# A change to a kernel

A Trainium2 kernel in raw Bass. Each change is traced through the code before it is run; then its result is given, and at the end why.

## The inputs

From the reference program:

~~~python
D_MODEL = 1024
BATCH = 1
SEQ = 256
DEPTH = 1
HEAD_DIM = 64
HEADS_DIFF = 4
HEADS_MOBA = 8
N_HEADS_TOTAL = HEADS_DIFF + HEADS_MOBA
DIFF_WIDTH = HEADS_DIFF * 2 * HEAD_DIM
MOBA_WIDTH = HEADS_MOBA * HEAD_DIM
MIX_WIDTH = DIFF_WIDTH + MOBA_WIDTH
IN_PROJ_WIDTH = 3 * MIX_WIDTH
DIFF_Q_BLOCK = 128
MOBA_BLOCK = 256
MOBA_TOPK = 3
MOBA_Q_CHUNK = 16
NUM_BUCKETS = 32
MAX_DISTANCE = 2048
N_GROUPS = 4
EXPERTS_PER_GROUP = 8
N_EXPERTS = N_GROUPS * EXPERTS_PER_GROUP
EXPERTS_PER_TOKEN = 2
EXPERT_HIDDEN = 256
DISPATCH_CHUNK = 256
RMS_EPS = 1e-6
NEG_INF = -1e30
DEPTH_2 = 2
N_A = DEPTH_2 // 2
N_B = DEPTH_2 - N_A
EXPAND = 2
D_INNER = EXPAND * D_MODEL
SSM_HEAD_DIM = 64
SSM_HEADS = D_INNER // SSM_HEAD_DIM
HEADS_PER_GROUP = SSM_HEADS // N_GROUPS
D_STATE = 128
CONV_K = 4
CONV_DIM = D_INNER + 2 * N_GROUPS * D_STATE
IN_PROJ_DIM = 2 * D_INNER + 2 * N_GROUPS * D_STATE + SSM_HEADS
CHUNK = 128
DT_MIN = 0.001
DT_MAX = 0.1
SB_HEAD_DIM = 64
SB_BLOCK = 128
def setup_inputs(seed=0):
    out = dict(first_inputs(seed))
    for name, value in second_inputs(seed + 1).items():
        if name != "x":
            out[name + "_2"] = value
    return out
def setup_inputs(seed=0):
    import zlib
    import numpy as np
    out = dict(_drawn_inputs(seed))
    spreads = {}
    factors = {'lambda_q1': 8.0,
     'moba_q_g': 3.306,
     'moba_k_g': 3.092,
     'm_conv_b_2': 6.623,
     'm_D_2': 2.779,
     'kv_norm_2': 4.254,
     'k_norm_2': 8.0,
     's_norm_2': 4.474,
     'q_norm_2': 8.0,
     'ple_norm_2': 6.426}
    for name, (base, spread) in spreads.items():
        noise = np.random.default_rng([zlib.crc32(name.encode()), seed]).standard_normal(out[name].shape)
        drawn = base * np.exp(spread * noise) if base else spread * noise
        out[name] = __import__('jax').numpy.asarray(drawn.astype(out[name].dtype))
    for name, factor in factors.items():
        out[name] = (out[name] * factor).astype(out[name].dtype)
    return out
~~~

## The kernel

This version passes the check below. Parts that the changes do not touch are left out, as marked.

~~~python
import math
from contextlib import ExitStack
import numpy as np
import concourse.bass as bass
from concourse import mybir
F32 = mybir.dt.float32
R32 = mybir.dt.float32r
I32 = mybir.dt.int32
ALU = mybir.AluOpType
ACT = mybir.ActivationFunctionType
AX = mybir.AxisListType
P = 128
D = 1024
S = 256
TT = S // P
KT = D // P
HD = 64
DIFF_HEADS, MOBA_HEADS = 4, 8
UNITS = DIFF_HEADS + MOBA_HEADS
MAPS = 2 * DIFF_HEADS + MOBA_HEADS
BUCKETS, MAX_DISTANCE = 32, 2048
EXPERTS, GROUPS, PER_GROUP, HIDDEN = 32, 4, 8, 256
SLOTS = 32
QUAD = 4
QUADS = EXPERTS // QUAD
D_INNER, SSM_HEADS, CONV_K = 2048, 32, 4
CONV_TILES = 24
SB_HEADS = 16
# ... lines 29 to 31 left out
RING = 12
UNIT = 2048
UNITS_A = 16
# ... lines 35 to 37 left out
HT_HI_SLOT = 3
ARENA = 19776
# ... lines 40 to 52 left out
def constants():
    a, b = np.arange(P)[:, None], np.arange(P)[None, :]
    parts = {
        "ident": a == b, "tri_le": a <= b, "tri_lt": a < b, "flip": a + b == P - 1,
# ... lines 57 to 70 left out
def two_blocks(nc, d, out):
# ... lines 72 to 74 left out
    with ctx:
        def sb(name, shape, dt=F32):
            return ctx.enter_context(nc.sbuf_tensor(name, shape, dt))
# ... lines 78 to 80 left out
        sb("slab", [P, 16 + RING * UNIT + ARENA + KT * S])
# ... lines 82 to 84 left out
        ring, ring_r = twin("ring", [P, RING, UNIT], 0)
        arena, arena_r = twin("arena", [P, ARENA], RING * UNIT)
        hT, hT_lo = twin("hT", [P, KT, S], RING * UNIT + ARENA)
        hT_hi = ring_r[:, HT_HI_SLOT, :].rearrange("p (a b) -> p a b", a=KT)
# ... lines 89 to 95 stand in the diff
        ga = sb("ga", [P, KT])
        headp = sb("headp", [P, 3, SSM_HEADS])
        nlam = sb("nlam", [P, 1])
        ss = sb("ss", [P, 6, 2, TT])
        rs = sb("rs", [P, 6, TT])
        pbuf = sb("pbuf", [P, TT, 256])
        counts_i = sb("counts_i", [P, 2], I32)
        banks = [ctx.enter_context(nc.psum_tensor(f"bank{i}", [P, 512], F32)) for i in range(8)]
# ... lines 104 to 106 left out
        class Arena:
# ... lines 108 to 111 left out
            def twin(self, *dims):
# ... lines 113 to 115 left out
                return [self.view(a[:, self.at - n:self.at], dims) for a in (arena, arena_r)]
# ... lines 117 to 123 left out
        def over(ap, *dims):
            n = ap.shape[1]
            return ap.unsqueeze(2).to_broadcast([P, n, dims[0]])
        def repeat(ap, n):
            return ap.unsqueeze(1).to_broadcast([P, n, ap.shape[1]])
        def cols(ap, n):
# ... lines 130 to 136 stand in the diff
        v_a = A(TT, D)
        qT_a, kT_a = A(KT, S), A(KT, S)
        hank, hank_lo = A.twin(UNITS, 256)
        _, hank_hi = A.twin(UNITS, 256)
# ... lines 141 to 144 left out
        ssd, rsd = A(UNITS, TT), A(UNITS, TT)
        hss, hrs = A(TT, 8), A(TT, 8)
        lamv = A(4, 64)
        lame = A(2)
# ... lines 149 to 154 stand in the diff
        xg = M(KT, P)
        selwT_q = M(S)
        hpre = M(2, 512)
        sg = M(QUAD, 64)
        hid = M(QUAD, 64)
        dn = M(D)
        rl = M(TT, 36)
        gmx, gex, gsum, gidx = M(TT), M(TT, GROUPS), M(TT), M(TT)
        geq, gc = M(TT, GROUPS), M(TT, GROUPS)
# ... lines 164 to 169 left out
        extra = [arena[:, ARENA - (i + 1) * UNIT:ARENA - i * UNIT] for i in range(EXTRA - 1)]
        extra.append(hT.rearrange("p a b -> p (a b)"))
        B = Arena()
        xc, xc_r = B.twin(CONV_TILES, S)
# ... lines 174 to 181 left out
        dta, dtu, dtw, dtl, dtq, dtv = (cols(seg[:, 0, 64 * i:64 * i + 64], TT) for i in range(6))
# ... lines 183 to 205 left out
        wr = sb("wr", [P, KT, 36])
        wdt = sb("wdt", [P, KT, SSM_HEADS])
        bias_dram = nc.dram_tensor("bias_rows", (UNITS, 384), F32, kind="Internal").ap()
        hi_a, lo_a, hi_w, lo_w, hi_turned, lo_turned, turned2, hi_turned2, lo_turned2, yT_hi_ready, yT_lo_ready, tap_ready = map(
            sem, ("hi_a", "lo_a", "hi_w", "lo_w", "hi_turned", "lo_turned", "turned2", "hi_turned2", "lo_turned2",
                  "yT_hi_ready", "yT_lo_ready", "tap_ready"))
        hank_hi_ready, hank_lo_ready = map(sem, ("hank_hi_ready", "hank_lo_ready"))
        x_loaded, const_loaded, rows_loaded, small_loaded, lam_loaded = map(sem, (
# ... lines 214 to 219 left out
        used_a, used_e, used_b = map(sem, ("used_a", "used_e", "used_b"))
        act_step, dve_step, pool_step = map(sem, ("act_step", "dve_step", "pool_step"))
        gains_ps, gains_ready, lam_sum, lam_exp = map(sem, (
            "gains_ps", "gains_ready", "lam_sum", "lam_exp"))
        ss_ready, hn_ready, turn_ps, turned, x_ready = map(sem, (
# ... lines 225 to 229 left out
        router_ps, exp_in, exp_out, msel_ready, rank_ps, npass_ready = map(
            sem, ("router_ps", "exp_in", "exp_out", "msel_ready", "rank_ps", "npass_ready"))
# ... lines 232 to 280 left out
        assert len(units_a) == UNITS_A and len(units_b) == UNITS_B
# ... lines 282 to 285 left out
        def e_slot(j):
            return (UNITS_A + j) % RING
        def e_full(slot):
            return 16 * (1 + sum(a_slot(n) == slot for n in range(UNITS_A)))
        def e_view(j, odd):
            return extra[j] if odd and j < EXTRA else ring[:, e_slot(j), :]
        def a_slot(n):
            return 4 + (n % SHORT - UNITS_A % SHORT) % SHORT
        def b_slot(n):
            return (UNITS_A + n % SHORT) % RING
        def b_full(n):
            return full_b[n % SHORT], 16 * (n // SHORT + 1)
        SPLIT = [n for n in range(UNITS_B) if n not in (AT_PLE0 + 1, AT_PLE1 + 1)]
        H_KV, H_MOUT = SPLIT.index(AT_KV), SPLIT.index(AT_MOUT)
        H_PLE0, H_SOUT, H_PLE1 = SPLIT.index(AT_PLE0), SPLIT.index(AT_SOUT), SPLIT.index(AT_PLE1)
        class WeightsA:
            split, slot, used, hi_ready, lo_ready = range(UNITS_A), a_slot, used_a, hi_a, lo_a
            def full(n):
                return full_a[a_slot(n)], 16 * (n // SHORT + 1)
        class WeightsB:
            split, slot, used, hi_ready, lo_ready, full = SPLIT, b_slot, used_b, hi_w, lo_w, b_full
        def w_hi(h):
            return ring_r[:, HI_SLOTS[h % 4], :]
        def maps_of(u):
            return [2 * u, 2 * u + 1] if u < DIFF_HEADS else [u + DIFF_HEADS]
# ... lines 311 to 317 stand in the diff
        @block.sync
        def _(sp):
            xin = d["x"][0].rearrange("(t p) n -> t p n", p=P)
            for t in range(TT):
                sp.dma_start(x[:, t, :], xin[t]).then_inc(x_loaded, 16)
            sp.dma_start(cols(ring[:, a_slot(0), :], 4), units_a[0]).then_inc(full_a[a_slot(0)], 16)
            sp.dma_start(consts[:, :], d["consts"]).then_inc(const_loaded, 16)
            for name, n in (("dq", "diff_q_g"), ("dk", "diff_k_g"), ("mq", "moba_q_g"), ("mk", "moba_k_g"),
                            ("sq", "q_norm_2"), ("sk", "k_norm_2")):
                at = GAIN[name]
                sp.dma_start(cols(rows_a[at:at + 1, :], 2), bass.AP(d[n].tensor, 0, [[HD, 1], [0, 2], [1, HD]]))\
                  .then_inc(rows_loaded, 16)
            sp.dma_start(rows_a[GAIN["sub"]:GAIN["sub"] + 1, :], d["diff_sub_g"]).then_inc(rows_loaded, 16)
            for n in range(1, UNITS_A):
                if n == 2:
                    sp.dma_start(tab[0:BUCKETS, :], d["rel_bias"]).then_inc(tab_loaded, 16)
                    sp.dma_start(onehot[0:BUCKETS + 1, :], d["onehot"]).then_inc(tab_loaded, 16)
                    for i, m in enumerate(("lambda_q1", "lambda_k1", "lambda_q2", "lambda_k2")):
                        sp.dma_start(lamv[:, i, :], d[m].to_broadcast([P, HD])).then_inc(lam_loaded, 16)
                    sp.wait_ge(rows_loaded, 16 * ROW_LOADS)
                if n == 6:
                    sp.dma_start(pbuf[:, :, :], d["p_2"][0, 0].rearrange("(t p) n -> p t n", p=P)).then_inc(p_loaded, 16)
                    for i, m in enumerate(("m_dt_bias_2", "m_A_log_2", "m_D_2")):
# ... lines 341 to 351 stand in the diff
                if n == 8:
                    sp.wait_ge(u_ready, 1)
                    sp.dma_start(bias_dram, u_sb[0:UNITS, :]).then_inc(bias_moved, 16)
                if n == 10:
                    sp.wait_ge(bias_moved, 16)
                    sp.dma_start(hank, bass.AP(bias_dram.tensor, 0, [[1, P], [384, UNITS], [1, 256]]))\
                      .then_inc(bias_moved, 16)
                if n >= SHORT:
                    sp.wait_ge(used_a, n - SHORT + 1)
                sp.dma_start(cols(ring[:, a_slot(n), :], 4), units_a[n]).then_inc(full_a[a_slot(n)], 16)
            for j, (v, e) in enumerate(QUAD_UNITS):
                sp.wait_ge(used_a, UNITS_A - SHORT + j + 1 if j < SHORT else min(UNITS_A, UNITS_A - 4 + j - SHORT + 1))
                sp.dma_start(ring[:, e_slot(j), :], v[e]).then_inc(full_a[e_slot(j)], 16)
            for j, (v, e) in enumerate(QUAD_UNITS):
# ... lines 366 to 372 stand in the diff
                  .then_inc(full_x[j] if j < EXTRA else full_a[e_slot(j)], 16)
            sp.wait_ge(npass_ready, 1)
            npass = sp.value_load(counts_i[0:1, 0:1], min_val=1, max_val=S // SLOTS)
            first_free = sp.value_load(counts_i[0:1, 1:2], min_val=QUADS * RING - RING + 1,
                                       max_val=S // SLOTS * QUADS * RING)
            with sp.Fori(1, npass * (QUADS // 2)) as pair:
                for odd in range(2):
                    for j, (v, e) in enumerate(QUAD_UNITS):
                        ago = 2 if j < EXTRA else 1
                        sp.wait_ge(used_e, pair * (2 * RING) + ((odd - ago) * RING + j + 1))
                        src = v[bass.ds((pair % (QUADS // 2)) * (2 * QUAD) + (odd * QUAD + e), 1)]
                        sp.dma_start(e_view(j, odd), src.rearrange("e p n -> (e p) n"))\
                          .then_inc(full_x[j] if odd and j < EXTRA else full_a[e_slot(j)], 16)
            for n in range(UNITS_B):
                if n < SHORT:
                    sp.wait_ge(used_e, first_free + n)
                else:
                    sp.wait_ge(used_b, n - SHORT + 1)
                dst = cols(ring[:, b_slot(n), :], 2 if n in (AT_PLE0 + 1, AT_PLE1 + 1) else 4)
                sp.dma_start(dst, units_b[n]).then_inc(full_b[n % SHORT], 16)
            sp.wait_ge(x_ready, 24)
            sp.dma_start(out[0].rearrange("(t p) n -> p t n", p=P), x[:, :, :]).then_inc(out_stored, 16)
            sp.wait_ge(out_stored, 16)
        @block.scalar
        def _(act):
            chain = [0]
            def link(ins):
                chain[0] += 1
# ... lines 401 to 407 stand in the diff
               .then_inc(rows_loaded, 16)
            act.dma_start(rows_c[0:96, :], d["m_conv_w_2"].rearrange("o j (k p) -> (o j k) p", p=P))\
               .then_inc(rows_loaded, 16)
            def squares(i, halves=(0, 1)):
                for half in halves:
                    for t in range(TT):
                        if i == 0:
                            act.wait_ge(x_loaded, 16 * TT)
                        else:
                            act.wait_ge(x_ready, 4 * i - 4 + 2 * half + t + 1)
                        at = (slice(None), t, slice(512 * half, 512 * half + 512))
                        act.activation(hn[at], x[at], ACT.Square, accum_out=ss[:, i, half, t:t + 1])\
                           .then_inc(ss_ready, 1)
            def hi(*hs, of=WeightsB):
                for h in hs:
                    act.wait_ge(*of.full(of.split[h]))
                    if h >= 4:
                        act.wait_ge(of.used, of.split[h - 4] + 1)
                    act.activation(w_hi(h), ring[:, of.slot(of.split[h]), :], ACT.Copy).then_inc(of.hi_ready, 1)
            def turned_hi(i, halves=(0, 1)):
                for n in range(2 * halves[0], 2 * halves[-1] + 2):
                    half, t = n // 2, n % 2
                    at = (slice(None), slice(4 * half, 4 * half + 4), slice(P * t, P * t + P))
                    act.wait_ge(turned, 4 * i + n + 1)
                    act.activation(hT_hi[at], hT[at], ACT.Copy).then_inc(hi_turned, 1)
            hi(0, of=WeightsA)
# ... lines 434 to 442 stand in the diff
                n_v = n_g = 0
                act.wait_ge(rs_ready, i + 1)
                pend = None
                def copy_turned(jj, dst, gain):
                    for t in range(TT):
                        act.wait_ge(t_ps, 2 * jj + t + 1)
                        src, to = cols(banks[4 + t][:, :], 4), dst[:, :, P * t:P * t + P]
                        if gain is None:
                            act.activation(to, src, ACT.Copy).then_inc(t_ready, 1)
                        else:
                            act.activation(to, src, ACT.Identity, scale=gain).then_inc(t_ready, 1)
                for c, kind in enumerate(kinds):
                    hi(h0 + 2 * c + 4, of=of)
                    act.wait_ge(used, at + 2 * c + 2)
                    for t in range(TT):
                        bank = banks[2 * (c % 2) + t]
                        if kind == "qk":
                            if j >= 1 and t == 0:
                                act.wait_ge(c_dve, 2 * j)
                            act.activation(sq[:, t, :], bank[:, :], ACT.Square, scale=rs[:, i, t:t + 1])\
                               .then_inc(c_act, 1)
                        elif kind == "v":
                            act.activation(v[:, t, 512 * n_v:512 * n_v + 512], bank[:, :], ACT.Identity,
                                           scale=rs[:, i, t:t + 1]).then_inc(c_act, 1)
                        else:
                            act.activation(gate[:, t, 512 * n_g:512 * n_g + 512], bank[:, :], ACT.Silu,
                                           scale=rs[:, i, t:t + 1])\
# ... lines 470 to 475 left out
                    hi(h0 + 2 * c + 5, of=of)
# ... lines 477 to 623 left out
            def embed(i):
                act.wait_ge(pT_ps, i + 1)
                act.activation(pT, cols(banks[6][:, :], 2), ACT.Copy).then_inc(pT_ready, 1)
            def sigmoids(i, at, c):
                act.wait_ge(rs_ready, 4 + 2 * i)
                act.wait_ge(used_b, at + 3 + 2 * c)
                for t in range(TT):
                    if c == 1:
                        act.wait_ge(x_ready, 12 + 8 * i + t + 1)
                    act.activation(sig[:, t, :], banks[2 * c + t][:, :], ACT.Sigmoid,
                                   scale=rs[:, 3 + 2 * i, t:t + 1]).then_inc(sig_ready, 1)
# ... lines 635 to 652 left out
            for n in range(4):
                half, t = n // 2, n % 2
# ... lines 655 to 691 left out
        def _(pool):
# ... lines 693 to 699 left out
            def link(ins):
                chain[0] += 1
                ins.then_inc(pool_step, 1)
                pool.wait_ge(pool_step, chain[0])
            def rsqrt(dst, src, eps, ready, step, done):
                pool.wait_ge(ready, step)
                link(pool.tensor_scalar(dst, src, eps, None, ALU.add))
                pool.tensor_tensor(dst, dst, C("neghalf")[:, 0:src.shape[1]], ALU.pow).then_inc(done, 1)
            def norm(i):
# ... lines 709 to 711 left out
                pool.tensor_tensor(rs[:, i, :], rs[:, i, :], C("neghalf")[:, 0:TT], ALU.pow).then_inc(rs_ready, 1)
                pool.wait_ge(rs_ready, i + 1)
            def project(i, hs, hr, hsum, hroot):
                for j in range(4):
                    for t in range(TT):
# ... lines 717 to 720 left out
                        pool.tensor_scalar(v, v, rs[:, i, t:t + 1], None, ALU.mult).then_inc(hroot, 1)
# ... lines 722 to 728 left out
            for k in range(8):
# ... lines 730 to 732 left out
                if k == 0:
                    pool.wait_ge(small_loaded, 16 * SMALL_LOADS)
                    pool.wait_ge(cb_ready, 2)
                    pool.wait_ge(decay_ready, 1)
                if c == 0:
# ... lines 738 to 740 left out
                    pool.tensor_tensor(cols(xdte, 8), cols(xdt[:, k % 2, :], 8),
                                       over(toend[:, 8 * g:8 * g + 8], HD), ALU.mult).then_inc(xdte_ready, 1)
                for b in range(2):
                    pool.wait_ge(dec_ready, 2 * k + b + 1)
                    v = cols(seg[:, k % 2, 512 * b:512 * b + 512], 4)
                    pool.tensor_tensor(v, v, repeat(cb[:, c, P * g:P * g + P], 4), ALU.mult).then_inc(m_ready, 1)
                pool.tensor_tensor(cols(y, 8), cols(y, 8), over(headp[:, 2, 8 * g:8 * g + 8], HD), ALU.mult)\
# ... lines 748 to 759 left out
        def _(dve):
            chain = [0]
            def link(ins):
                chain[0] += 1
# ... lines 764 to 770 stand in the diff
                for t in range(TT):
                    dve.wait_ge(rs_ready, i + 1)
                    src, dst = x[:, t, :], hn[:, t, :]
                    if permuted:
                        src, dst = src.rearrange("p (j k) -> p k j", k=KT), cols(dst, KT)
                    dve.tensor_scalar(dst, src, rs[:, i, t:t + 1], None, ALU.mult)\
                       .then_inc(hn_ready, 1)
            def lo(*hs, of=WeightsB):
                for h in hs:
                    slot = of.slot(of.split[h])
                    dve.wait_ge(of.hi_ready, h + 1)
                    dve.tensor_tensor(ring_r[:, slot, :], ring[:, slot, :], w_hi(h).bitcast(F32), ALU.subtract)\
                       .then_inc(of.lo_ready, 1)
            def part(n):
                return slice(None), slice(4 * (n // 2), 4 * (n // 2) + 4), slice(P * (n % 2), P * (n % 2) + P)
            def low(i, n):
# ... lines 787 to 798 stand in the diff
                        low(i, n)
                if second is not None:
                    for n in range(2 * halves[0], 2 * halves[-1] + 2):
                        half = n // 2
                        dve.tensor_tensor(hT2[part(n)], cols(banks[bank0 + n % 2][:, :], 4),
                                          over(second[:, 4 * half:4 * half + 4], P), ALU.mult).then_inc(turned2, 1)
            def G(name, n=KT):
                return gcol[:, GAIN[name]:GAIN[name] + n]
            dve.wait_ge(gains_ready, 2)
            lo(0, of=WeightsA)
            turn(0, G("norm1"), split=True)
            lo(1, of=WeightsA)
            for i, a in enumerate(("dq", "mq", "sq")):
                at = GAIN[a]
                link(dve.tensor_scalar(gq[:, i:i + 1], gcol[:, at:at + 1], gcol[:, at + 1:at + 2], 8.0,
                                       ALU.mult, ALU.mult))
            link(dve.memset(ga[:, :], 1.0))
# ... lines 816 to 821 stand in the diff
                ins = dve.tensor_reduce(lame[:, i:i + 1], lamv[:, 2 * i, :], AX.X, ALU.add)
# ... lines 823 to 833 stand in the diff
                    lo(*([h0 + 2 * c + 3] if c else []), h0 + 2 * c + 4, of=of)
                    if of is WeightsA and c == 2:
                        dve.wait_ge(hank_hi_ready, 1)
# ... lines 837 to 841 left out
                    for t in range(TT):
                        dve.wait_ge(c_act, 2 * c + t + 1)
                        dve.tensor_reduce(hs[:, t, :], cols(sq[:, t, :], 8), AX.X, ALU.add).then_inc(hsum, 1)
                    for t in range(TT):
                        dve.wait_ge(hroot, 2 * j + t + 1)
                        dve.tensor_tensor(cols(qk[:, j % 2, t, :], 8), cols(banks[2 * (c % 2) + t][:, :], 8),
                                          over(hr[:, t, :], HD), ALU.mult).then_inc(c_dve, 1)
                    j += 1
                lo(h0 + 2 * len(kinds) + 3, of=of)
            project(["qk", "qk", "v", "qk", "qk", "v"], proj_act, proj_dve, qkT_ps,
                    sq_a, qk_a, hss, hrs, hss_ready, hrs_ready, of=WeightsA)
# ... lines 853 to 859 left out
            def combine(u):
# ... lines 861 to 876 left out
                for t, (lo, hi) in enumerate(parts):
                    pa = probs[:, a % 4, lo:hi]
                    ins = dve.scalar_tensor_tensor(pa, pa, prec[:, a, t:t + 1], probs[:, b % 4, lo:hi],
# ... lines 880 to 897 left out
            for u in range(UNITS + 2):
                if u + 1 < UNITS:
                    maxima(u + 1)
                if u < UNITS:
# ... lines 902 to 904 left out
            turn(1, ga, split=True, bank0=3)
            def add_product(c, bank0, used, at):
                dve.wait_ge(used, at)
                for t in range(TT):
                    xv = x[:, t, 512 * c:512 * c + 512]
# ... lines 910 to 920 stand in the diff
            link(dve.tensor_tensor(geq, gl, over(gmx, 4), ALU.is_equal))
            dve.tensor_tensor(gex, gl, over(gmx, 4), ALU.subtract).then_inc(exp_in, 1)
            link(dve.tensor_tensor(gc, geq, repeat(C("iota_low")[:, 0:4], TT), ALU.mult))
            link(dve.tensor_reduce(gidx, gc, AX.X, ALU.min))
            link(dve.tensor_tensor(geq, repeat(C("iota_low")[:, 0:4], TT), over(gidx, 4), ALU.is_equal))
            link(dve.tensor_scalar(gc, geq, -NEG, NEG, ALU.mult, ALU.add))
            for t in range(TT):
                ins = dve.tensor_tensor(cols(el[:, t, :], GROUPS), cols(rl[:, t, GROUPS:36], GROUPS),
                                        over(gc[:, t, :], PER_GROUP), ALU.add)
            link(ins)
            def pick(vals, mx, oh):
                link(dve.tensor_reduce(mx, vals, AX.X, ALU.max))
                link(dve.tensor_tensor(eq, vals, over(mx, EXPERTS), ALU.is_equal))
                link(dve.tensor_tensor(cand, eq, repeat(C("iota_low"), TT), ALU.mult))
                link(dve.tensor_reduce(i1, cand, AX.X, ALU.min))
                link(dve.tensor_tensor(oh, repeat(C("iota_low"), TT), over(i1, EXPERTS), ALU.is_equal))
# ... lines 937 to 949 left out
            link(dve.tensor_tensor(oh1, oh1, over(w1, EXPERTS), ALU.mult))
            link(dve.tensor_tensor(oh2, oh2, over(w2, EXPERTS), ALU.mult))
# ... lines 952 to 966 left out
            with dve.Fori(0, npass) as r:
# ... lines 968 to 975 left out
                with dve.Fori(0, QUADS) as g:
                    q = r * QUADS + g
                    for b in range(2):
                        dve.wait_ge(gather_ps, q * 2 + (b + 1))
                        dve.tensor_tensor(xg[:, 4 * b:4 * b + 4, :], cols(banks[4 + b][:, :], 4),
                                          over(g2[:, 4 * b:4 * b + 4], P), ALU.mult).then_inc(xg_ready, 1)
# ... lines 982 to 994 left out
            for half in range(2):
                for t in range(TT):
                    dve.tensor_copy(x[:, t, 512 * half:512 * half + 512], banks[2 * t + half][:, :])\
                       .then_inc(x_ready, 1)
            dve.wait_ge(x_ready, 8)
# ... lines 1000 to 1004 left out
            def turned_y(j):
                c, g = j // 4, j % 4
                dve.wait_ge(yT_ps, j + 1)
                dve.tensor_tensor(yT[:, 4 * g:4 * g + 4, P * c:P * c + P], cols(banks[6 + j % 2][:, :], 4),
                                  over(gcol[:, 48 + 4 * g:52 + 4 * g], P), ALU.mult).then_inc(yT_ready, 1)
# ... lines 1010 to 1036 left out
            def conv(ci):
                dve.wait_ge(tap_ready, ci + 1)
                c = XBC_ORDER[ci]
                for tap in range(CONV_K - 2, -1, -1):
                    lag = CONV_K - 1 - tap
                    for k in range(4):
                        tile = 4 * c + k
                        src = banks[2 * (ci % 2) + k // 2][:, 256 * (k % 2):256 * (k % 2) + 256 - lag]
# ... lines 1045 to 1071 left out
            for k in range(8):
# ... lines 1073 to 1079 left out
                dve.tensor_tensor(cols(xdt[:, k % 2, :], 8), cols(banks[k % 2][:, :], 8),
                                  over(dtb[:, c, 8 * g:8 * g + 8], HD), ALU.mult).then_inc(xdt_ready, 1)
# ... lines 1082 to 1106 left out
            def gated(i, c):
                for t in range(TT):
# ... lines 1109 to 1111 left out
                    dve.tensor_tensor(xv, xv, pret[:, t, :], ALU.add).then_inc(x_ready, 1)
# ... lines 1113 to 1124 left out
            for n in range(4):
                half, t = n // 2, n % 2
# ... lines 1127 to 1182 left out
        def _(pe):
            ident = C("ident")
            def turn(i, wait, src=hn, bank0=6, halves=(0, 1)):
                for n in range(2 * halves[0], 2 * halves[-1] + 2):
                    half, t = n // 2, n % 2
                    pe.wait_ge(*wait(n))
                    if n >= 2 or i >= 1:
                        pe.wait_ge(turned, 4 * i + n - 1)
                    if i == 5 and n >= 2:
                        pe.wait_ge(turned2, n - 1)
                    for k in range(4):
                        kt = 4 * half + k
                        ins = pe.transpose(banks[bank0 + n % 2][:, P * k:P * k + P],
                                           src[:, t, P * kt:P * kt + P], ident)
                    ins.then_inc(turn_ps, 1)
            def product(hi, low, bank0, u0, n_units, ready=None, n_kt=None, kt0=0, of=WeightsB,
                        middle=None):
                n_kt = n_kt or 4 * n_units
                for i in range(n_units):
                    h = of.split.index(u0 + i)
                    pe.wait_ge(of.lo_ready, h + 1)
                    if ready is not None:
                        pe.wait_ge(ready[0], ready[1] + 2 * i + 2)
                    wh, wl = cols(w_hi(h), 4), cols(ring_r[:, of.slot(u0 + i), :], 4)
                    for t in range(TT):
                        if t == 1 and middle is not None:
                            middle()
                        for k in range(4):
                            kt = kt0 + 4 * i + k
                            a, b = hi[:, kt, P * t:P * t + P], low[:, kt, P * t:P * t + P]
                            pe.matmul(banks[bank0 + t][:, :], a, wh[:, k, :], start=kt == 0, stop=False)
                            pe.matmul(banks[bank0 + t][:, :], a, wl[:, k, :], start=False, stop=False)
                            ins = pe.matmul(banks[bank0 + t][:, :], b, wh[:, k, :], start=False,
                                            stop=kt == n_kt - 1)
# ... lines 1217 to 1223 stand in the diff
                pe.wait_ge(tab_loaded, 32)
                pe.wait_ge(ones_set, 1)
                pe.wait_ge(turned, 4)
                pe.matmul(banks[7][0:UNITS, 0:384], tab[0:BUCKETS + 1, :], onehot[0:BUCKETS + 1, :],
                          start=True, stop=True).then_inc(u_ps, 1)
            def project(kinds, multiply, c_act, c_dve, t_ps, t_ready, qk):
# ... lines 1230 to 1232 left out
                def turn_qk(jj):
                    for t in range(TT):
# ... lines 1235 to 1237 left out
                        for p in range(4):
                            ins = pe.transpose(banks[4 + t][:, P * p:P * p + P], qk[:, jj % 2, t, P * p:P * p + P],
                                               ident)
                        ins.then_inc(t_ps, 1)
                for c, kind in enumerate(kinds):
# ... lines 1243 to 1252 left out
                        j += 1
                if pend is not None:
                    turn_qk(pend)
            def multiply_a(c, bank0):
# ... lines 1257 to 1266 stand in the diff
            pe.wait_ge(proj_act, 12)
            pe.wait_ge(proj_dve, 8)
            pe.wait_ge(qkT_ready, 8)
            def logits(u):
                for m in maps_of(u):
                    if m >= 4:
                        pe.wait_ge(probs_ready, m - 3)
                    r0, pair, bank = HD * (m % 2), m // 2, banks[LOGIT_BANKS[m % 4]]
                    for t, lo, hi in ((0, 0, 128), (1, 128, 384)):
                        n = hi - lo
                        pe.matmul(bank[:, lo:hi], qT_a[r0:r0 + HD, pair, P * t:P * t + P],
                                  kT_a[r0:r0 + HD, pair, 0:n], start=True, stop=False)
                        pe.matmul(bank[:, lo:hi], flip_r, hank_hi[:, u, 256 - n:256], start=False, stop=False)
                        ins = pe.matmul(bank[:, lo:hi], flip_r, hank_lo[:, u, 256 - n:256], start=False, stop=True)
                    ins.then_inc(logits_ps, 1)
# ... lines 1282 to 1287 stand in the diff
                    if u >= 2:
                        pe.wait_ge(wT_ready, u - 1)
                    m, bank = maps_of(u)[0], banks[3 + u % 2]
# ... lines 1291 to 1298 stand in the diff
                    if v >= 2:
                        pe.wait_ge(y_ready, v - 1)
                    bank, w = banks[5 + v % 2], wT[:, v % 2, :]
# ... lines 1302 to 1304 left out
                    pe.matmul(bank[:, 128:128 + n], w[:, 256:384], v_a[:, 1, at:at + n], start=False, stop=True)\
                      .then_inc(pv_ps, 1)
            turn(1, lambda n: (y_ready, DIFF_HEADS), bank0=3, halves=(0,))
# ... lines 1308 to 1327 stand in the diff
            pe.matmul(b[:, 32:64], C("ones"), msel[:, 0, :], start=True, stop=False)
# ... lines 1329 to 1334 stand in the diff
            pe.sem_inc(scatter_ps, 1)
            pe.sem_inc(selT_ps, 1)
            with pe.Fori(0, npass) as r:
                with pe.Fori(0, QUADS // 2) as pair_i:
                    pair = r * (QUADS // 2) + pair_i
                    for odd in range(2):
# ... lines 1341 to 1343 left out
                        for b in range(2):
                            for k in range(4):
                                kt = 4 * b + k
                                for t in range(TT):
                                    ins = pe.matmul(banks[4 + b][:, P * k:P * k + P], hn[:, t, P * kt:P * kt + P],
# ... lines 1349 to 1407 left out
                        for half in range(2):
                            pe.wait_ge((dn0_ready, dn1_ready)[half], q + 2)
# ... lines 1410 to 1415 left out
            pe.wait_ge(lo_turned, 12)
# ... lines 1417 to 1493 left out
            for k in range(8):
                if k + 1 < 8:
                    step_in(k + 1)
                if k < 6:
                    c, half = 1 + k // 2, k % 2
# ... lines 1499 to 1517 left out
            for g in range(4):
                product(yT_hi, yT_lo, 0, AT_MOUT + g, 1, ready=(yT_lo_ready, 3 + g), n_kt=16, kt0=4 * g,
                        middle=(lambda: turn_y(6 + g)) if g < 2 else None)
# ... lines 1521 to 1527 left out
            def embedding(i, at, x_from):
                base = 12 + 12 * i
                product(hT_hi, hT_lo, 0, at, 1, ready=(lo_turned, base), n_kt=KT,
                        middle=lambda: turn(4 + 3 * i, lambda n: (x_ready, x_from + n + 1), src=x, halves=(1,)))
                pe.wait_ge(*b_full(at + 1))
                w = cols(ring[:, b_slot(at + 1), :], 2)
                for c in range(2):
                    if c == 1:
                        pe.wait_ge(turned, 20 + 12 * i)
# ... lines 1537 to 1552 left out
            def multiply(c, bank0):
                if c == 0:
                    product(hT_hi, hT_lo, bank0, AT_KV, 1, ready=(lo_turned, 16), n_kt=KT,
                            middle=lambda: turn(5, lambda n: (x_ready, 12 + n + 1), src=x, bank0=4, halves=(1,)))
# ... lines 1557 to 1601 left out
            product(hT_hi, hT_lo, 0, AT_SOUT, 1, ready=(lo_turned, 20), n_kt=KT,
                    middle=lambda: turn(6, lambda n: (o_ready, SB_HEADS), halves=(1,)))
            product(hT_hi, hT_lo, 0, AT_SOUT + 1, 1, ready=(lo_turned, 22), n_kt=KT, kt0=4)
            pe.wait_ge(turned, 28)
# ... lines 1606 to 1630 left out
~~~

## The check

Each version is built for the chip and then run in the instruction-level simulator with its race detector on. The run must end, and the outputs must be finite and agree with the reference within bounds. A version can fail by a data race, a semaphore race, a deadlock, NaN or inf, wrong values, a read of memory that it has not written, or a refusal by the build. The simulator fills memory that was never written with NaN and refuses most reads of bytes that still belong to an earlier tile. The race detector takes semaphore waits and drains, with what follows from them, as order. Queue order serves between TensorE's matmuls and transposes, except in the row-tile case below; on another engine it does not order a compute instruction's write after an earlier compute instruction's read, whatever the distance. It also counts as data races, when nothing orders them, two engines on one PSUM bank and 32-partition quadrant, reads included; two matmuls from different row tiles of one tiling mode into one bank and quadrant; and two Pool instructions in which different Q7 cores both read or both write the same 16 partitions, the cores being counted from each operand's start partition. A wait on an engine's compute instruction covers its earlier compute instructions. Most reads of SBUF or PSUM bytes last written under another tensor's name are refused, padding included.

## Change 1, to the kernel above

~~~diff
--- before.py
+++ after.py
@@ -89,7 +89,7 @@
         consts = sb("consts", [P, n_const])
         x = sb("x_residual", [P, TT, D])
         hn = sb("hn", [P, TT, D])
-        gcol = sb("gcol", [P, 96])
+        gcol = sb("gcol", [P, 104])
         ccol = sb("ccol", [P, 96])
         g2 = sb("g2", [P, KT])
         gq = sb("gq", [P, 3])
@@ -130,7 +130,7 @@
             return ap.rearrange("p (a b) -> p a b", a=n)
         GAIN = {"norm1": 0, "m_norm": 8, "kv": 16, "s_norm": 24, "ple0": 32, "ple1": 40,
                 "ynorm": 48, "conv_b": 64, "dq": 88, "dk": 89, "mq": 90, "mk": 91, "sq": 92,
-                "sk": 93, "sub": 94}
+                "sk": 93, "sub": 94, "norm2": 95}
         A = Arena()
         qk_a = A(2, TT, 512)
         sq_a = A(TT, 512)
@@ -149,6 +149,7 @@
         rows_a, rows_c = A(P), A(P)
         u_sb, tab, onehot = A(384), A(UNITS), A(384)
         y_a = hn
+        xT = arena[:, 0:KT * S].rearrange("p (a b) -> p a b", a=KT)
         M = Arena()
         sel = M(TT, EXPERTS * SLOTS)
         selw_q = M(TT, P)
@@ -311,7 +312,7 @@
         def unit_of(m):
             return m // 2 if m < 2 * DIFF_HEADS else m - DIFF_HEADS
         SMALL_LOADS = 10
-        ROW_LOADS = 15
+        ROW_LOADS = 16
         SPLIT_TURNS = [0, 1, 3, 4, 5, 6, 7]
         LOGIT_BANKS = [0, 1, 2, 7]
         block = ctx.enter_context(nc.Block())
@@ -341,11 +342,11 @@
                         sp.dma_start(headp[:, i, :], d[m].to_broadcast([P, SSM_HEADS])).then_inc(small_loaded, 16)
                     sp.dma_start(g2[:, :], d["norm2_g"].rearrange("o (p k) -> (o p) k", k=KT))\
                       .then_inc(small_loaded, 16)
-                    sp.dma_start(wr[:, :, 0:GROUPS], d["router_group"][0].rearrange("(p k) n -> p k n", k=KT))\
+                    sp.dma_start(wr[:, :, 0:GROUPS], d["router_group"][0].rearrange("(k p) n -> p k n", p=P))\
                       .then_inc(small_loaded, 16)
                     for g in range(GROUPS):
                         sp.dma_start(wr[:, :, GROUPS + PER_GROUP * g:GROUPS + PER_GROUP * (g + 1)],
-                                     d["router_expert"][0, g].rearrange("(p k) n -> p k n", k=KT))\
+                                     d["router_expert"][0, g].rearrange("(k p) n -> p k n", p=P))\
                           .then_inc(small_loaded, 16)
                     sp.dma_start(wdt[:, :, :], d["m_in_2"][0][:, 5120:5152].rearrange("(k p) n -> p k n", p=P))\
                       .then_inc(small_loaded, 16)
@@ -366,7 +367,7 @@
                 if j == 0:
                     sp.wait_ge(x_ready, 2)
                 if j == EXTRA - 1:
-                    sp.wait_ge(router_ps, 1)
+                    sp.wait_ge(used_a, UNITS_A)
                 if j >= EXTRA:
                     sp.wait_ge(used_e, j + 1)
                 sp.dma_start(e_view(j, 1), v[QUAD + e])\
@@ -401,7 +402,8 @@
                 ins.then_inc(act_step, 1)
                 act.wait_ge(act_step, chain[0])
             for name, n in (("norm1", "norm1_g"), ("m_norm", "m_norm_2"), ("s_norm", "s_norm_2"),
-                            ("ynorm", "m_ynorm_2"), ("conv_b", "m_conv_b_2"), ("ple0", "ple_norm_2")):
+                            ("ynorm", "m_ynorm_2"), ("conv_b", "m_conv_b_2"), ("ple0", "ple_norm_2"),
+                            ("norm2", "norm2_g")):
                 v = d[n].rearrange("o (k p) -> (o k) p", p=P)
                 act.dma_start(rows_a[GAIN[name]:GAIN[name] + v.shape[0], :], v).then_inc(rows_loaded, 16)
             act.dma_start(rows_a[GAIN["kv"]:GAIN["kv"] + KT, :], d["kv_norm_2"].rearrange("(k p) -> k p", p=P))\
@@ -434,9 +436,10 @@
             squares(0)
             turned_hi(0)
             hi(1, of=WeightsA)
+            hi(2, of=WeightsA)
             act.wait_ge(lam_sum, 1)
             act.activation(lame[:, :], lame[:, :], ACT.Exp).then_inc(lam_exp, 1)
-            hi(2, 3, of=WeightsA)
+            hi(3, of=WeightsA)
             def project(kinds, used, at, c_act, c_dve, t_ps, t_ready, sq, v, gate, turned_to, i, h0=0,
                         of=WeightsB):
                 j = 0
@@ -764,7 +767,7 @@
                 ins.then_inc(dve_step, 1)
                 dve.wait_ge(dve_step, chain[0])
             dve.memset(tab[BUCKETS:BUCKETS + 1, :], 1.0).then_inc(ones_set, 1)
-            for i, (dst, n) in enumerate(((gcol, 95), (ccol, 96))):
+            for i, (dst, n) in enumerate(((gcol, 103), (ccol, 96))):
                 dve.wait_ge(gains_ps, i + 1)
                 dve.tensor_copy(dst[:, 0:n], banks[4 + i][:, 0:n]).then_inc(gains_ready, 1)
             def norm(i, permuted=False):
@@ -787,12 +790,12 @@
                 dve.wait_ge(hi_turned, 4 * SPLIT_TURNS.index(i) + n + 1)
                 dve.tensor_tensor(hT_lo[part(n)], hT[part(n)], hT_hi[part(n)].bitcast(F32), ALU.subtract)\
                    .then_inc(lo_turned, 1)
-            def turn(i, gain, second=None, split=False, bank0=6, halves=(0, 1)):
+            def turn(i, gain, second=None, split=False, bank0=6, halves=(0, 1), dst=hT):
                 for n in range(2 * halves[0], 2 * halves[-1] + 2):
                     half = n // 2
                     dve.wait_ge(turn_ps, 4 * i + n + 1)
                     src = cols(banks[bank0 + n % 2][:, :], 4)
-                    dve.tensor_tensor(hT[part(n)], src, over(gain[:, 4 * half:4 * half + 4], P), ALU.mult)\
+                    dve.tensor_tensor(dst[part(n)], src, over(gain[:, 4 * half:4 * half + 4], P), ALU.mult)\
                        .then_inc(turned, 1)
                     if split and n % 2:
                         low(i, n - 1)
@@ -816,6 +819,7 @@
             dve.tensor_scalar(ga[:, 0:4], G("sub", 1).to_broadcast([P, 4]), 1.0 - LAMBDA_INIT, None, ALU.mult)\
                .then_inc(gains_ready, 1)
             dve.wait_ge(gains_ready, 3)
+            lo(2, of=WeightsA)
             dve.wait_ge(lam_loaded, 16 * 4)
             for i in range(2):
                 link(dve.tensor_tensor(lamv[:, 2 * i, :], lamv[:, 2 * i, :], lamv[:, 2 * i + 1, :], ALU.mult))
@@ -823,11 +827,11 @@
                 if i == 0:
                     link(ins)
             ins.then_inc(lam_sum, 1)
+            lo(3, of=WeightsA)
             dve.wait_ge(lam_exp, 1)
             link(dve.tensor_scalar(nlam[:, :], lame[:, 1:2], lame[:, 0:1], -LAMBDA_INIT, ALU.subtract, ALU.add))
             dve.wait_ge(u_ps, 1)
             dve.tensor_copy(u_sb[0:UNITS, :], banks[7][0:UNITS, 0:384]).then_inc(u_ready, 1)
-            lo(2, 3, of=WeightsA)
             def project(kinds, c_act, c_dve, t_ps, sq, qk, hs, hr, hsum, hroot, h0=0, of=WeightsB):
                 j = 0
                 for c, kind in enumerate(kinds):
@@ -910,11 +914,12 @@
                     dve.tensor_tensor(xv, banks[bank0 + t][:, :], xv, ALU.add).then_inc(x_ready, 1)
             for c in range(2):
                 add_product(c, 2 * c, used_a, 12 + 2 * c + 2)
-            dve.wait_ge(x_ready, 4)
+                turn(2, G("norm2"), halves=(c,), dst=xT)
             norm(1, permuted=True)
-            turn(2, g2)
             dve.wait_ge(router_ps, 1)
-            link(dve.tensor_copy(rl, cols(banks[4][:, 0:72], 2)))
+            for t in range(TT):
+                ins = dve.tensor_scalar(rl[:, t, :], banks[4 + t][:, 0:36], rs[:, 1, t:t + 1], None, ALU.mult)
+            link(ins)
             iota32 = C("iota")
             gl = rl[:, :, 0:GROUPS]
             link(dve.tensor_reduce(gmx, gl, AX.X, ALU.max))
@@ -1217,7 +1222,7 @@
                     ins.then_inc(of.used, 1)
             pe.wait_ge(const_loaded, 16)
             pe.wait_ge(rows_loaded, 16 * ROW_LOADS)
-            pe.transpose(banks[4][:, 0:95], rows_a[0:95, :], ident[0:95, 0:95]).then_inc(gains_ps, 1)
+            pe.transpose(banks[4][:, 0:103], rows_a[0:103, :], ident[0:103, 0:103]).then_inc(gains_ps, 1)
             pe.transpose(banks[5][:, 0:96], rows_c[0:96, :], ident[0:96, 0:96]).then_inc(gains_ps, 1)
             turn(0, lambda n: (x_loaded, 16 * TT), src=x, halves=(0,))
             def bias_rows():
@@ -1257,10 +1262,11 @@
                 if c == 0:
                     product(hT_hi, hT_lo, bank0, 0, 1, ready=(lo_turned, 0), n_kt=KT, of=WeightsA,
                             middle=lambda: turn(0, lambda n: (x_loaded, 16 * TT), src=x, halves=(1,)))
-                    product(hT_hi, hT_lo, bank0, 1, 1, ready=(lo_turned, 2), n_kt=KT, kt0=4, of=WeightsA,
-                            middle=bias_rows)
+                    product(hT_hi, hT_lo, bank0, 1, 1, ready=(lo_turned, 2), n_kt=KT, kt0=4, of=WeightsA)
                 else:
-                    product(hT_hi, hT_lo, bank0, 2 * c, 2, of=WeightsA)
+                    product(hT_hi, hT_lo, bank0, 2 * c, 1, n_kt=KT, of=WeightsA,
+                            middle=bias_rows if c == 1 else None)
+                    product(hT_hi, hT_lo, bank0, 2 * c + 1, 1, n_kt=KT, kt0=4, of=WeightsA)
             project(["qk", "qk", "v", "qk", "qk", "v"], multiply_a,
                     proj_act, proj_dve, qkT_ps, qkT_ready, qk_a)
             pe.wait_ge(hank_lo_ready, 1)
@@ -1282,6 +1288,8 @@
             logits(0)
             logits(1)
             for u in range(UNITS + 1):
+                if u + 2 < UNITS:
+                    logits(u + 2)
                 if u < UNITS:
                     pe.wait_ge(w_ready, u + 1)
                     pe.wait_ge(probs_ready, maps_of(u)[0] + 1)
@@ -1291,8 +1299,6 @@
                     for i in range(3):
                         ins = pe.transpose(bank[:, P * i:P * i + P], probs[:, m % 4, P * i:P * i + P], ident)
                     ins.then_inc(wT_ps, 1)
-                if u + 2 < UNITS:
-                    logits(u + 2)
                 if u >= 1:
                     v = u - 1
                     pe.wait_ge(wT_ready, v + 1)
@@ -1308,20 +1314,23 @@
             product(hT_hi, hT_lo, 0, 12, 1, ready=(lo_turned, 4), n_kt=KT, of=WeightsA,
                     middle=lambda: turn(1, lambda n: (y_ready, UNITS), bank0=3, halves=(1,)))
             product(hT_hi, hT_lo, 0, 13, 1, ready=(lo_turned, 6), n_kt=KT, kt0=4, of=WeightsA)
-            product(hT_hi, hT_lo, 2, 14, 2, of=WeightsA)
-            pe.wait_ge(x_ready, 4)
+            product(hT_hi, hT_lo, 2, 14, 1, n_kt=KT, of=WeightsA)
+            turn(2, lambda n: (x_ready, n + 1), src=x, halves=(0,))
+            product(hT_hi, hT_lo, 2, 15, 1, n_kt=KT, kt0=4, of=WeightsA)
+            pe.wait_ge(small_loaded, 16 * SMALL_LOADS)
+            for half in range(2):
+                if half == 1:
+                    turn(2, lambda n: (x_ready, n + 1), src=x, halves=(1,))
+                pe.wait_ge(turned, 10 + 2 * half)
+                for t in range(TT):
+                    for kt in range(4 * half, 4 * half + 4):
+                        ins = pe.matmul(banks[4 + t][:, 0:36], xT[:, kt, P * t:P * t + P], wr[:, kt, :],
+                                        start=kt == 0, stop=kt == KT - 1)
+            ins.then_inc(router_ps, 1)
             for t in range(TT):
                 for half in range(2):
                     pe.matmul(banks[2 * t + half][:, :], ident, x[:, t, 512 * half:512 * half + 512],
                               start=True, stop=True)
-            turn(2, lambda n: (hn_ready, n % 2 + 1))
-            pe.wait_ge(turned, 12)
-            pe.wait_ge(small_loaded, 16 * SMALL_LOADS)
-            for t in range(TT):
-                for kt in range(KT):
-                    ins = pe.matmul(banks[4][:, 36 * t:36 * t + 36], hT[:, kt, P * t:P * t + P], wr[:, kt, :],
-                                    start=kt == 0, stop=kt == KT - 1)
-            ins.then_inc(router_ps, 1)
             pe.wait_ge(msel_ready, 1)
             b = banks[5]
             pe.matmul(b[:, 0:32], C("tri_lt"), msel[:, 0, :], start=True, stop=True)
@@ -1329,6 +1338,7 @@
             pe.matmul(b[:, 32:64], C("tri_lt"), msel[:, 1, :], start=False, stop=True)
             pe.matmul(b[:, 64:96], C("ones"), msel[:, 0, :], start=True, stop=False)
             pe.matmul(b[:, 64:96], C("ones"), msel[:, 1, :], start=False, stop=True).then_inc(rank_ps, 1)
+            pe.wait_ge(hn_ready, 2)
             pe.wait_ge(npass_ready, 1)
             npass = pe.value_load(counts_i[0:1, 0:1], min_val=1, max_val=S // SLOTS)
             pe.sem_inc(fold_ps, 4)
~~~

### Trace

1. Hunks in order:
- `gcol` grows from 96 to 104 columns.
- `GAIN["norm2"]` = 95.
- `xT` is a view of arena elements 0:2048.
- `ROW_LOADS` 15→16.
- `wr` is loaded as `(k p)`.
- The SP wait for the `hT` extra slot goes from `router_ps` to `used_a`.
- ACT loads `norm2_g`, and `hi(2)`/`hi(3)` are split.
- DVE copies 103 gain columns; `turn` gains `dst`; `lo(2)`/`lo(3)` move up.
- DVE turns x (scaled by the gain) into `xT` per half; router logits come from banks 4 and 5 and are scaled by `rs`.
- PE transposes 103 rows; `bias_rows` moves to c=1; products are split.
- `logits(u+2)` moves ahead of the transposes.
- The router runs per half, before the identity matmuls; a `hn_ready` wait is added.

2. Rows. SP loads six doubled rows plus `sub`, 7. ACT loads 7 in the loop, then `kv`, then `m_conv_w_2`, 9. The sum is 16 = `ROW_LOADS`. `norm2` fills rows 95..102, after `sub` at 94. The transpose takes rows 0:103 with a 103×103 identity; the copy covers columns 0:103; `G("norm2")` reads 95:103. Every column read is written. `gcol` grows by 32 bytes per partition; the whole sum cannot be formed because `n_const` is left out.

3. Layout. `xT[p, kt, s]` = x[s, 128kt+p]·norm2[128kt+p], and `wr[p, kt, n]` now holds row 128kt+p. They match. `rs[:, 1, t]` scales token rows, and bank 4+t holds tile t, so `rl` equals the normalised logits. The gather keeps permuted `hn` and `g2`, as `xg` does.

4. Startup on ACT, DVE and PE. ACT: hi 0, squares, turned_hi, hi 1, hi 2, wait `lam_sum`, exp, hi 3. DVE: `lo(2)` needs `hi_ready` 3, which needs nothing of lambda. It then increments `lam_sum`, and `lo(3)` waits `hi_ready` 4, reachable because ACT has its `lam_sum`. Then come `lam_exp` and `u_ps`. Could `u_ps` now be stuck? PE gives it at t=1 of unit 2, which needs `lo_ready` 3, already issued. Unit 2 is loaded by SP at n=2, before the `u_ready` wait at n=8. At n=9 and below, the `used_a` waits ask for at most the first few units, which do not need `hank`. PE lines 1243-1252, which might hold a wait before `multiply_a(1)`, are left out; banks 2 and 3 are fresh for c=1, and nothing printed asks for DVE there.

5. `bias_rows` writes bank 7, last read by DVE in turn 0; its `pe.wait_ge(turned, 4)` covers that. The interleaved matmul is in a different bank from the open group of bank 2. Splitting a two-unit product into two calls with `n_kt=KT` and `kt0=4` leaves `start=kt == 0`, the stop and two `used` increments unchanged.

6. Attention. Does `logits(u+2)` wait for something that needs this trip's transposes? u=0: maps 4,5 wait `probs_ready` 1,2, unit 0. u=1: maps 6,7 wait 3,4, unit 1. u=2: map 8 waits 5, first map of unit 2. u=9: map 15 waits 12, which is map 11, unit 7. None goes beyond unit u. Probs of map m use slot m%4, last held by m-4: for map 4 that is map 0 of unit 0, transposed in trip 0. No cycle appears. Banks 0,1,2,7 are rewritten only after the exponentials four maps back. The printed `combine` lines use `probs`; its remaining lines are left out.

7. `xT` bytes. `qk_a = A(2, TT, 512)` holds arena 0:2048, and `sel` holds the same range in M. The last `qk_a` readers are PE transposes, before the turn_ps that DVE waits on. `sel` belongs to the routing phase: DVE waits `router_ps` before any routing work. Its writer's lines are not printed, but it needs the ranks, which follow `msel_ready`. The extra views in the arena sit at its top, away from 0:2048.

8. Turn 2 counts. PE after unit 14: n=0 waits `x_ready` 1 and `turned` 7; n=1 waits 2 and 8. DVE gives `x_ready` 1,2 after `used_a` 14, and that is unit 13, already issued. DVE then waits `turn_ps` 9,10 and raises `turned` to 10. Unit 15 follows, then `used_a` 16, `x_ready` 3,4. PE waits `turned` 10 and multiplies half 0, transposes n=2,3 (with `turned` 9 and 10 freeing banks 6,7), then waits 12. DVE waits `turn_ps` 11,12. This closes without a cycle. DVE's second `add_product` writes columns 512:1024 after PE has read 0:512.

9. Banks. Banks 6,7: the pv of unit 11 in bank 6 is covered by `y_ready` 12, the logits of map 15 in bank 7 by the `probs_ready` 16 wait for unit 11. Banks 4,5 for the router: turn 1's bank 4 is read before `turned` 8; bank 5's pv of unit 10 is before `y_ready` 12. The group in each bank stays open across half 1's transposes. Would those clear its written-bits? The Trainium skill's PSUM page makes `first_mm` clear one bank only, and the transposes go to banks 6,7. The rank matmuls reuse bank 5 after `msel_ready`, later than DVE's read.

10. Removed waits. PE's `x_ready` 4 before the identity matmuls is met by n=3's wait of 4. DVE's own `x_ready` 4 before `norm(1)`: `norm` waits `rs_ready` 2, built on ACT's squares, which wait up to `x_ready` 4. PE's `hn_ready` is restored by `pe.wait_ge(hn_ready, 2)` before the gather. `g2` is read after `router_ps`, which follows PE's `small_loaded` wait.

11. The DMA into `hT` now waits `used_a` 16. The last `hT` readers are PE products up to unit 15; ACT and DVE reads of it precede `lo_turned`, which PE waited on. Turn 2 no longer writes `hT`. Ordered.

12. New operands: `tensor_scalar` takes one PSUM input and a [P,1] SBUF scalar, and `xT` and `wr` are both fp32 in SBUF. These are legal. The later `link(ins)` covers both `rl` writes.

13. No fault follows from the printed lines. The riskiest new access is the `xT` write over `qk_a`/`sel`, closed by `turn_ps` before it and `router_ps` after it; the omitted PE project waits leave a small deadlock risk. The forecast is a pass.

Verdict before the run: it passes the check (chance of passing: 84 in 100).

### Result

The version passed the check.

## Why change 1 passed

A near version deadlocked:

~~~text
DeadlockException: Deadlock detected!
simulate(): machine quiescent with 65 timeline(s) still parked — deadlock:
  core 0 I-1420: parked on SemWait { wait: SyncWait { sync_type: semaphore, id: 249, ant_name: Some("hss_ready"), wait_mode: sem_ge_imm, wait_value: Some(1), wait_reg: None }, receive_overhead_ns: 35 }
  core 0 I-1710: parked on SemWait { wait: SyncWait { sync_type: semaphore, id: 121, ant_name: Some("u_ps"), wait_mode: sem_ge_imm, wait_value: Some(1), wait_reg: None }, receive_overhead_ns: 7 }
[cut]
~~~

From that version to this one:

~~~diff
--- before.py
+++ after.py
@@ -437,7 +437,8 @@
             turned_hi(0)
             hi(1, of=WeightsA)
+            hi(2, of=WeightsA)
             act.wait_ge(lam_sum, 1)
             act.activation(lame[:, :], lame[:, :], ACT.Exp).then_inc(lam_exp, 1)
-            hi(2, 3, of=WeightsA)
+            hi(3, of=WeightsA)
             def project(kinds, used, at, c_act, c_dve, t_ps, t_ready, sq, v, gate, turned_to, i, h0=0,
                         of=WeightsB):
@@ -819,4 +820,5 @@
                .then_inc(gains_ready, 1)
             dve.wait_ge(gains_ready, 3)
+            lo(2, of=WeightsA)
             dve.wait_ge(lam_loaded, 16 * 4)
             for i in range(2):
@@ -826,9 +828,9 @@
                     link(ins)
             ins.then_inc(lam_sum, 1)
+            lo(3, of=WeightsA)
             dve.wait_ge(lam_exp, 1)
             link(dve.tensor_scalar(nlam[:, :], lame[:, 1:2], lame[:, 0:1], -LAMBDA_INIT, ALU.subtract, ALU.add))
             dve.wait_ge(u_ps, 1)
             dve.tensor_copy(u_sb[0:UNITS, :], banks[7][0:UNITS, 0:384]).then_inc(u_ready, 1)
-            lo(2, 3, of=WeightsA)
             def project(kinds, c_act, c_dve, t_ps, sq, qk, hs, hr, hsum, hroot, h0=0, of=WeightsB):
                 j = 0
@@ -1263,7 +1265,7 @@
                     product(hT_hi, hT_lo, bank0, 1, 1, ready=(lo_turned, 2), n_kt=KT, kt0=4, of=WeightsA)
                 else:
-                    product(hT_hi, hT_lo, bank0, 2 * c, 2, of=WeightsA)
-                if c == 1:
-                    bias_rows()
+                    product(hT_hi, hT_lo, bank0, 2 * c, 1, n_kt=KT, of=WeightsA,
+                            middle=bias_rows if c == 1 else None)
+                    product(hT_hi, hT_lo, bank0, 2 * c + 1, 1, n_kt=KT, kt0=4, of=WeightsA)
             project(["qk", "qk", "v", "qk", "qk", "v"], multiply_a,
                     proj_act, proj_dve, qkT_ps, qkT_ready, qk_a)
~~~

The easiest place to break is the startup order between DVE and PE. DVE stops at `dve.wait_ge(u_ps, 1)`, and PE gives `u_ps` only in `bias_rows`, which now runs inside the product of unit 2. That product first waits `pe.wait_ge(of.lo_ready, h + 1)`, which is 3 for unit 2. `lo(2, of=WeightsA)` stands ahead of the `u_ps` wait, so the wait can be met. `lo(2)` also precedes the `lam_sum` increment, so ACT must give `hi_ready` 3 before its own `lam_sum` wait. `hi(2, of=WeightsA)` in front of that wait does so.

In the near version `lo(2, 3, of=WeightsA)` stood after the `u_ps` wait. PE ran `product(..., 2 * c, 2)` before `bias_rows()`, so it needed `lo_ready` 3 and then 4 first. DVE waited for PE and PE for DVE. The message shows I-1710 parked on `u_ps` ≥ 1. I-1420 on `hss_ready` ≥ 1 is likely a consequence, since DVE increments that only in `project`, after the `u_ps` wait. The cut part should hold PE's wait on `lo_ready` (likely).

The rule comes from the code: an increment placed behind a wait on the same queue cannot serve what that wait depends on. By the printed lines, moving both `lo` calls, with the ACT order to match, would break the cycle even with the old PE order (not run).

On a chip. No chip run of this version is shown, and a pass in the simulator leaves that open.

The trace in hindsight. The forecast was right. Step 4 decided it: it followed `u_ps` to `lo_ready` 3 and found `lo(2)` already issued, with `hi(2)` ahead of the `lam_sum` wait. Step 13 ranked the `xT` write as the riskiest access, while the near run shows the startup order as a place that did break; `xT` is ordered as step 7 says. Steps 4 and 6 rested partly on left-out lines: PE's waits in `project`, and the rest of `combine`. Step 2 could not form the SBUF total, and step 7 did not see the writer of `sel`. The pass settles these doubts, those about order for the simulator only.

To carry over. When a PE job whose result DVE awaits is moved behind a later product, check that every `lo_ready` increment that product needs is issued ahead of DVE's wait, and every `hi_ready` increment it needs ahead of any ACT wait that DVE answers only behind the matching `lo` or behind its own wait.
